# A change to a kernel

A Trainium2 kernel in raw Bass. Each change is traced through the code before it is run; then its result is given, and at the end why.

## The inputs

From the reference program:

~~~python
D_MODEL = 1024
BATCH = 1
SEQ = 2048
DEPTH = 1
CHUNK = 64
Q_BLOCK = 128
D_MIX = D_MODEL
D_ATTN = D_MIX // 2
D_RWKV = D_MIX - D_ATTN
DH_A = 64
DV_A = 2 * DH_A
H_A = D_ATTN // DV_A
ROT_DIM = DH_A // 4
ROPE_THETA = 500000.0
QK_NORM_EPS = 1e-6
SUBLN_EPS = 1e-5
RWKV_HEAD = 64
H_R = D_RWKV // RWKV_HEAD
DECAY_LORA = 64
AAA_LORA = 64
GATE_LORA = 128
LN_X_EPS = 64e-5
RWKV_COLS = 3 * D_RWKV + DECAY_LORA + AAA_LORA + GATE_LORA
D_IN = 3 * D_ATTN + RWKV_COLS
N_GROUPS = 4
EXPERTS_PER_GROUP = 8
N_EXPERTS = N_GROUPS * EXPERTS_PER_GROUP
TOP_K = 2
D_EXPERT = 512
MOE_BLOCK = 128
NORM_EPS = 1e-6
kernel_name = 'hymba_diffattn_rwkv7_hmoe_block'
_drawn_inputs = setup_inputs
def setup_inputs(seed: int = 0) -> dict:
    key = jax.random.key(seed)
    ks = iter(jax.random.split(key, 32))
    f32 = jnp.float32
    L = DEPTH
    nrm = lambda shape, sc: jax.random.normal(next(ks), shape, f32) * sc
    uni = lambda shape, lo, hi: jax.random.uniform(next(ks), shape, f32, lo, hi)
    return {
        'x': nrm((BATCH, SEQ, D_MODEL), 1.0),
        'ln1_g': 1.0 + nrm((L, D_MODEL), 0.02),
        'w_in': nrm((L, D_MODEL, D_IN), D_MODEL ** -0.5),
        'q_norm_g': 1.0 + nrm((L, DH_A), 0.02),
        'k_norm_g': 1.0 + nrm((L, DH_A), 0.02),
        'lambda_q1': nrm((L, DH_A), 0.1),
        'lambda_k1': nrm((L, DH_A), 0.1),
        'lambda_q2': nrm((L, DH_A), 0.1),
        'lambda_k2': nrm((L, DH_A), 0.1),
        'subln_g': 1.0 + nrm((L, DV_A), 0.02),
        'shift_mu': uni((L, RWKV_COLS), 0.0, 1.0),
        'w0': uni((L, D_RWKV), -6.5, -1.5),
        'w_lora_up': nrm((L, DECAY_LORA, D_RWKV), 0.1),
        'a0': nrm((L, D_RWKV), 0.1),
        'a_lora_up': nrm((L, AAA_LORA, D_RWKV), AAA_LORA ** -0.5),
        'g_lora_up': nrm((L, GATE_LORA, D_RWKV), GATE_LORA ** -0.5),
        'k_k': 0.85 + nrm((L, D_RWKV), 0.02),
        'k_a': 1.0 + nrm((L, D_RWKV), 0.02),
        'r_k': nrm((L, D_RWKV), 0.1),
        'ln_x_g': 1.0 + nrm((L, D_RWKV), 0.02),
        'ln_x_b': nrm((L, D_RWKV), 0.02),
        'w_out': nrm((L, D_MIX, D_MODEL), D_MIX ** -0.5),
        'ln2_g': 1.0 + nrm((L, D_MODEL), 0.02),
        'w_router_group': nrm((L, D_MODEL, N_GROUPS), D_MODEL ** -0.5),
        'b_router_group': nrm((L, N_GROUPS), 0.01),
        'w_router_expert': nrm((L, D_MODEL, N_EXPERTS), D_MODEL ** -0.5),
        'b_router_expert': nrm((L, N_EXPERTS), 0.01),
        'w_exp_gate': nrm((L, N_EXPERTS, D_MODEL, D_EXPERT), D_MODEL ** -0.5),
        'w_exp_up': nrm((L, N_EXPERTS, D_MODEL, D_EXPERT), D_MODEL ** -0.5),
        'w_exp_down': nrm((L, N_EXPERTS, D_EXPERT, D_MODEL), D_EXPERT ** -0.5),
    }
def setup_inputs(seed=0):
    import zlib
    import numpy as np
    out = dict(_drawn_inputs(seed))
    spreads = {}
    factors = {'k_norm_g': 8.992,
     'lambda_q1': 64.0,
     'w_lora_up': 2.739,
     'a0': 2.672,
     'k_k': 10.58,
     'k_a': 3.524,
     'ln_x_g': 9.498,
     'ln_x_b': 3.942,
     'b_router_group': 18.569,
     'b_router_expert': 13.527,
     'q_norm_g': 2.687,
     'lambda_k2': 3.045,
     'subln_g': 4.393,
     'ln2_g': 3.472}
    for name, (base, spread) in spreads.items():
        noise = np.random.default_rng([zlib.crc32(name.encode()), seed]).standard_normal(out[name].shape)
        drawn = base * np.exp(spread * noise) if base else spread * noise
        out[name] = __import__('jax').numpy.asarray(drawn.astype(out[name].dtype))
    for name, factor in factors.items():
        out[name] = (out[name] * factor).astype(out[name].dtype)
    return out
~~~

## The kernel

This version passes the check below. Parts that the changes do not touch are left out, as marked.

~~~python
from contextlib import ExitStack
import concourse.bass as bass
from concourse import mybir
import numpy as np
F32 = mybir.dt.float32
I32 = mybir.dt.int32
U32 = mybir.dt.uint32
ACT = mybir.ActivationFunctionType
ALU = mybir.AluOpType
AX = mybir.AxisListType.X
P = 128
D = 1024
S = 2048
KC = D // P
GT = 256
NG = S // GT
NT = S // P
# ... lines 18 to 21 left out
NPAIR = 4
C = 64
NCH = S // C
CPG = GT // C
ROW = 5 * C + 1
# ... lines 27 to 30 left out
BT = 64
NB = 2 * S // BT + 2 * NE
# ... lines 33 to 39 left out
PC_N = 60
class Pool:
    def __init__(self, nc, ctx, tag):
        self.nc, self.ctx, self.tag = nc, ctx, tag
    def sb(self, name, shape, dt=F32):
        return self.ctx.enter_context(self.nc.sbuf_tensor(f"{self.tag}_{name}", shape, dt))
    def ps(self, name, shape, dt=F32):
        return self.ctx.enter_context(self.nc.psum_tensor(f"{self.tag}_{name}", shape, dt))
    def sem(self, name):
        return self.ctx.enter_context(self.nc.semaphore(f"{self.tag}_{name}"))
class Count:
    def __init__(self, sem, turn, per):
        self.sem, self.turn, self.per, self.n = sem, turn, per, 0
# ... lines 53 to 75 left out
for _p in range(NPAIR):
# ... lines 77 to 83 left out
ORDER_A = [x for j in range(NM) for x in AUX_A[j]]
ORDER_D = [x for j in range(NM) for x in AUX_D[j]]
NA, ND = len(ORDER_A), len(ORDER_D)
# ... lines 87 to 102 stand in the diff
        reset = m.sb("reset", [P, GT])
        stat = m.sb("stat", [P, 3, XT])
# ... lines 105 to 120 left out
        st = m.sb("st", [P, CPG, ROW])
# ... lines 122 to 130 left out
        big = [m.ps(f"big{i}", [P, 512]) for i in range(2)]
        aux_a = [m.ps(f"aux_a{i}", [P, 512]) for i in range(2)]
# ... lines 133 to 138 stand in the diff
        s_x = [m.sem(f"x{i}") for i in range(XT)]
        s_cs = m.sem("cs")
        s_rms = m.sem("rms")
        s_rstd = m.sem("rstd")
        s_xs = m.sem("xs")
# ... lines 144 to 166 left out
        s_dve = m.sem("dve")
        o_st, o_bon, o_g, o_q, o_v = (m.sem(n) for n in ("o_st", "o_bon", "o_g", "o_q", "o_v"))
        block = ctx.enter_context(nc.Block())
        w_v = io["w_in"][0].rearrange("(k p) n -> p k n", p=P)
# ... lines 171 to 183 left out
        def _(sp):
            def weights(n):
                for c0, c1 in SHARES[n]:
                    sp.dma_start(w_in[:, :, c0:c1], w_v[:, :, c0:c1]).then_inc(s_w[n], 16)
            sp.dma_start(xt[:, 0, :], io["x"][0:P, :]).then_inc(s_x[0], 16)
            sp.dma_start(cols[:, :], io["cols"]).then_inc(s_first, 16)
            sp.dma_start(ident[:, :], io["c_ident"]).then_inc(s_first, 16)
# ... lines 191 to 193 left out
                weights(n)
            for dst, src in aux:
# ... lines 196 to 201 stand in the diff
            with sp.Fori(0, NG) as g:
                sp.wait_ge(s_qo, 8 * g + 1)
                sp.dma_start(cosin[:, :, :], io["c_cosin"][:, :, bass.ds(g * GT, GT)]).then_inc(s_cs, 16)
                for j, (kind, i) in enumerate(MAIN):
# ... lines 206 to 209 left out
                    for what, p in AUX_A[j]:
                        if what == "g":
                            sp.wait_ge(s_aa_free, NA * g + ORDER_A.index((what, p)) + 3)
                            sp.dma_start(dr["g"][p, :, bass.ds(g * GT, GT)], gout[:, :]).then_inc(o_g, 16)
                        if what == "kk":
                            sp.wait_ge(s_prep, 4 * g + p + 2)
                            sp.dma_start(dr["chunks"][bass.ds(g * CPG, CPG), :, p, :].rearrange("c p n -> p c n"),
                                         st[:, :, :]).then_inc(o_st, 16)
                    for what, p in AUX_D[j]:
                        if what == "bonus":
                            sp.wait_ge(s_ad_free, ND * g + ORDER_D.index((what, p)) + 3)
                            sp.dma_start(dr["bonus"][p, :, bass.ds(g * GT, GT)], bon[:, :]).then_inc(o_bon, 16)
                    for p in TURNS[j]:
# ... lines 223 to 225 left out
                        sp.dma_start(dr["qk"][HEADS[p], :, bass.ds(g * GT, GT)], qo[:, :]).then_inc(o_q, 16)
                    if kind == "v":
                        sp.wait_ge(s_evac, NM * g + j + 3)
                        sp.dma_start(dr["v"][bass.ds(g * GT + i * P, P), :], vo[:, :]).then_inc(o_v, 16)
            for sem, n in ((o_g, 4), (o_st, 4), (o_bon, 4), (o_q, 6), (o_v, XT)):
# ... lines 231 to 236 stand in the diff
                pool.wait_ge(s_cs, 16 * g + 16)
                for p in range(8):
# ... lines 239 to 304 left out
        def _(act):
# ... lines 306 to 326 left out
            with act.Fori(0, NG) as g:
                ch = Count(s_act, g + 1, XT)
                na = 0
                for j, (kind, i) in enumerate(MAIN):
# ... lines 331 to 360 left out
                    for what, p in AUX_A[j]:
                        act.wait_ge(s_aa, NA * g + na + 1)
                        src = aux_a[na % 2][:, 0:GT]
# ... lines 364 to 379 left out
        def _(dve):
# ... lines 381 to 389 left out
            dve.tensor_scalar(ncol[:, 8:12], cols[:, PC_KA:PC_KA + 4], -1.0, 1.0, ALU.mult, ALU.add).then_inc(s_ncol, 1)
# ... lines 391 to 394 left out
            def scale_xT(g, half, t):
                dve.wait_ge(s_tp, XT * g + t + 1)
                dve.tensor_tensor(xnT[:, half, :, t * P:(t + 1) * P], tp[:, :, :],
                                  wide(cols[:, PC_LN1:PC_LN1 + KC], P), ALU.mult).then_inc(s_xnT, 1)
            def group(g, half):
# ... lines 400 to 403 left out
                for j, (kind, i) in enumerate(MAIN):
# ... lines 405 to 408 left out
                    if kind == "mix":
                        u = ubuf[:, j % 2, :]
                        if j < 2:
                            dst = lo[:, j, :]
                        else:
                            dst = krv[:, (j - 2) // 3 % 2, (j - 2) % 3, :]
# ... lines 415 to 428 left out
                    for what, p in AUX_A[j]:
                        ready = NA * g + ORDER_A.index((what, p)) + 3
                        if what == "kk":
                            k, r, v = (krv[:, p % 2, n, :] for n in range(3))
                            dve.wait_ge(s_aa_free, ready)
# ... lines 434 to 446 left out
                            dve.tensor_copy(st[:, :, 5 * C:5 * C + 1], chunked(dec[:, 0, :])[:, :, C - 1:C]).then_inc(s_prep, 1)
                        if what == "norm":
                            dve.wait_ge(s_aa_free, ready)
# ... lines 450 to 453 left out
                    for what, p in AUX_D[j]:
                        dve.wait_ge(s_ad, ND * g + nd + 1)
                        src = aux_d[nd % 2][:, 0:GT]
                        nd += 1
                        dve.wait_ge(o_bon, 64 * g + 16 * p + 16)
                        dve.tensor_tensor(bon[:, :], src, krv[:, p % 2, 2, :], ALU.mult).then_inc(s_ad_free, 1)
# ... lines 460 to 508 left out
def attention_steps():
    steps = []
    for k in range(NU + LAG + 3):
# ... lines 512 to 526 left out
        if 0 <= k - LAG - 3 < NU:
            u = k - LAG - 3
# ... lines 529 to 543 stand in the diff
        pd = m.sb("pd", [P, 4, SEG])
        tt = m.sb("tt", [P, 2, SEG])
# ... lines 546 to 549 left out
        cf = m.sb("cf", [P, RE, 2, 4])
        small = m.sb("small", [P, 4, 2])
# ... lines 552 to 558 stand in the diff
        s_ldv = [m.sem(f"ldv{x}") for x in range(2)]
        s_sc = m.sem("scores")
# ... lines 561 to 571 left out
        s_dve = m.sem("dve")
# ... lines 573 to 578 left out
        def _(sp):
            def load(h):
                x = h % 2
                after(sp, s_sc, NU_H * (h - 1))
                if h > 0:
                    sp.dma_start(qT[x][:, :], dr["qk"][h]).then_inc(s_ld[x], 16)
                    sp.dma_start(kT[x][:, :], dr["qk"][h + H_A]).then_inc(s_ld[x], 16)
# ... lines 586 to 599 stand in the diff
                    h, i, w = t // NT, t % NT, width(u)
                    if u == first_unit(h * NT) and h > 0:
                        pe.wait_ge(s_ld[h % 2], 32 * ((h + 1) // 2))
# ... lines 603 to 657 left out
        def _(pool):
            for kind, u in STEPS:
                if kind == "scale":
                    (t, s), w = UNITS[u], width(u)
                    pool.wait_ge(s_cf, t + 1)
                    after(pool, s_pd, u - 1)
                    pool.tensor_scalar(tt[:, u % 2, 0:w], e[:, u % RE, 1, 0:w], cf[:, t % RE, 1, s:s + 1], None,
# ... lines 665 to 671 stand in the diff
            dve.tensor_reduce(lam[:, 0:2], pairs[:, :, 0, :], AX, ALU.add).then_inc(s_lam, 1)
            dve.wait_ge(s_lam, 4)
# ... lines 674 to 678 left out
            ch = Count(s_dve, 0, 5 * NT * H_A)
            for kind, u in STEPS:
# ... lines 681 to 708 left out
                if kind == "out":
                    t = u
                    dve.wait_ge(s_pv, last_unit(t) + 1)
                    h, i = t // NT, t % NT
                    dve.tensor_copy(keep["o"][:, i, h * P:(h + 1) * P], op[t % 2][:, 0:P]).then_inc(s_o, 1)
            ch.end("attend, VectorE")
PE_TURN = (("s1", 0), ("gl", 3), ("r5", 1), ("gbk", 3), ("bk", 2), ("r1", 2), ("s2", 0), ("r2", 2), ("s3", 0), ("v", 2), ("r6", 1),
           ("r3q", 2), ("r3l", 2), ("r7", 1), ("y1", 0), ("r4", 2), ("y2", 0), ("r8", 1), ("s0", 1))
ACT_TURN = (("s1", 0), ("r5", 1), ("bk", 2), ("r1", 2), ("sa", 0), ("r2", 2), ("v", 2), ("r3l", 2), ("r7", 1), ("y", 0))
DVE_TURN = (("gl", 3), ("gbk", 3), ("sa", 0), ("r2", 2), ("s3", 0), ("r6", 1), ("st", 0), ("r3q", 2), ("r4", 2), ("r8", 1))
AHEAD = 3
RINGS = {"gl": 3, "g": 4, "tbk": 3, "sv": 3}
LOADS = 5
# ... lines 722 to 735 stand in the diff
        tbk = [m.sb(f"tbk{n}", [P, 2, NPAIR, C]) for n in range(RINGS["tbk"])]
        sv = [m.sb(f"sv{n}", [P, NPAIR, 2 * C]) for n in range(RINGS["sv"])]
        w2 = [m.sb(f"w2{n}", [P, NPAIR, 3 * C]) for n in range(2)]
        q5 = [m.sb(f"q5{n}", [P, NPAIR, C]) for n in range(2)]
        state = [m.sb(f"state{n}", [P, NPAIR, C]) for n in range(2)]
        w4 = m.sb("w4", [P, NPAIR, 2, C])
        l8 = m.sb("l8", [P, NPAIR, C])
        q0, q1, q2, q3 = (m.sb(f"q{n}", [P, NPAIR, C]) for n in range(4))
        ty = [m.sb(f"ty{n}", [P, NPAIR, 2 * C]) for n in range(2)]
        sa0 = m.sb("sa0", [P, NPAIR, C])
# ... lines 746 to 752 stand in the diff
        s_dve = m.sem("dve")
        s_init = m.sem("init")
        s_w0 = m.sem("w0_done")
        block = ctx.enter_context(nc.Block())
        on_pe, on_act, on_dve = counts(PE_TURN), counts(ACT_TURN), counts(DVE_TURN)
# ... lines 758 to 763 stand in the diff
            return p % 2 == 0
        def whole(couple):
            return couple.rearrange("p a n -> p (a n)").rearrange("p (r q n) -> p r q n", r=2, q=NPAIR)
        def keys(couple):
            return couple.rearrange("p (r a) n -> p r (a n)", r=2)[:, :, 0:NPAIR * C]
# ... lines 769 to 772 left out
        def banks(k):
            a, b, c, d = 0, 1, 2, 3
            for _ in range(k + AHEAD):
                a, b, c, d = d, a, b, c
# ... lines 777 to 792 stand in the diff
                pool.wait_ge(s_dve, on_dve["gbk", c])
                for h in range(2):
                    rows = HALVES[h]
                    ins = pool.tensor_tensor(split(w2[c % 2][rows, :, W0]), g[c % RINGS["g"]][rows, :, 2 * h:2 * h + 2, LO],
                                             eye[rows, :].unsqueeze(1).unsqueeze(1).broadcast_to([C, 2, 2, C]), ALU.add)
                ins.then_inc(s_w0, 1)
        @block.tensor
        def _(pe):
# ... lines 801 to 812 left out
            def b_of(p):
                return slice(2 * C, 3 * C) if p < 2 else slice(3 * C, 4 * C)
# ... lines 815 to 821 stand in the diff
                        pe.wait_ge(s_dve, on_dve["st", S_ - 1])
                    pe.wait_ge(s_pe, on_pe["s0", S_])
                    for p, r, f, t, u, j in by_features():
# ... lines 825 to 831 stand in the diff
                        ins = product(bb[t, j, LO], xn[f, p, A], xn[f, p, b_of(p)])
                    ins.then_inc(s_pe, 1)
                if live(B_):
                    pe.wait_ge(s_dve, on_dve["r4", B_])
# ... lines 836 to 840 left out
                    for p, r, f, t, u, j in by_features():
                        product(bc[f, p, LO], q2[t, j, :], eye[t, :])
                        ins = product(bc[f, p, HI], l[t, j, 1, :], q2[t, j, :])
                    ins.then_inc(s_pe, 1)
                if live(N_):
                    for p, r, f, t, u, j in by_features():
                        ins = product(whole(bd)[:, r, p, :], xn[f, p, BK], xn[f, p, AR])
                    ins.then_inc(s_pe, 1)
                if live(A_):
                    if live(N_):
                        pe.wait_ge(s_dve, on_dve["gl", N_])
                    else:
                        pe.wait_ge(s_dve, on_dve["r8", S_])
                    for p, r, f, t, u, j in by_features():
                        ins = product(keys(bb)[:, r, p * C:(p + 1) * C], xa[f, p, BK], eye[f, :])
                    ins.then_inc(s_pe, 1)
                    pe.wait_ge(s_dve, on_dve["gbk", A_])
# ... lines 858 to 868 left out
                    ins.then_inc(s_pe, 1)
                if live(S_):
                    pe.wait_ge(s_dve, on_dve["r8", S_])
# ... lines 872 to 874 left out
                    ins.then_inc(s_pe, 1)
                if live(A_):
                    pe.wait_ge(s_act, on_act["r1", A_])
                    pe.wait_ge(s_w0, A_ + 1)
                    if live(N_):
                        pe.wait_ge(s_dve, on_dve["gbk", N_])
# ... lines 881 to 889 left out
                    ins.then_inc(s_pe, 1)
                if live(S_):
                    pe.wait_ge(s_act, on_act["sa", S_])
                    pe.wait_ge(s_dve, on_dve["sa", S_])
                    for p, r, f, t, u, j in by_features():
                        ins = product(ba[f, p, LO], tbk[S_ % RINGS["tbk"]][:, r, p, :], sv[S_ % RINGS["sv"]][:, p, features(r)])
                    ins.then_inc(s_pe, 1)
                if live(A_):
# ... lines 898 to 900 left out
                    ins.then_inc(s_pe, 1)
                if live(B_):
# ... lines 903 to 907 left out
                    ins.then_inc(s_pe, 1)
                if live(A_):
                    pe.wait_ge(s_dve, on_dve["r2", A_])
# ... lines 911 to 913 left out
                    ins.then_inc(s_pe, 1)
                    if live(S_):
                        pe.wait_ge(s_dve, on_dve["s3", S_])
                    for p, r, f, t, u, j in by_tokens():
                        ins = product(ba[t, j, LO], w4[t, j, 0, :], w4[t, j, 1, :])
                    ins.then_inc(s_pe, 1)
                if live(B_):
                    pe.wait_ge(s_dve, on_dve["r6", B_])
# ... lines 922 to 925 left out
                    ins.then_inc(s_pe, 1)
                if live(S_):
# ... lines 928 to 931 left out
                    ins.then_inc(s_pe, 1)
                if live(A_):
                    pe.wait_ge(s_dve, on_dve["r3q", A_])
# ... lines 935 to 937 left out
                    ins.then_inc(s_pe, 1)
                if live(S_):
                    pe.wait_ge(s_pe, on_pe["y1", S_])
                    for p, r, f, t, u, j in by_features():
                        ins = product(bb[f, p, LO], sv[S_ % RINGS["sv"]][:, p, features(r)], gs[:, r, p, HI], False, not first(p))
                    ins.then_inc(s_pe, 1)
                if live(B_):
                    pe.wait_ge(s_act, on_act["r7", B_])
                    if not live(A_) and live(S_):
                        pe.wait_ge(s_dve, on_dve["s3", S_])
                    for p, r, f, t, u, j in by_features():
                        ins = product(ba[t, j, LO], ty[1][f, p, LO], ty[1][f, p, HI])
                    ins.then_inc(s_pe, 1)
                    pe.wait_ge(s_act, on_act["v", B_])
                    if live(A_):
                        pe.wait_ge(s_dve, on_dve["r4", A_])
                    for p, r, f, t, u, j in by_tokens():
# ... lines 955 to 961 stand in the diff
        @block.scalar
        def _(act):
            def copy(name, c, *pairs, after=None):
                act.wait_ge(s_pe, on_pe[after or name, c])
                for dst, src in pairs:
                    ins = act.activation(dst, src, ACT.Copy)
                ins.then_inc(s_act, 1)
            def turn(k):
                S_, B_, A_ = k, k + 1, k + 2
# ... lines 971 to 982 left out
                if live(A_):
                    act.wait_ge(s_dve, on_dve["r2", A_])
# ... lines 985 to 995 left out
        def _(dve):
            def add(name, c, new, src, old):
                dve.wait_ge(s_pe, on_pe[name, c])
                dve.tensor_tensor(new[:, :, :], src, old[:, :, :], ALU.add).then_inc(s_dve, 1)
            def turn(k):
                S_, B_, A_, N_ = k, k + 1, k + 2, k + 3
                ba, bb, bc, bd = banks(k)
                if live(N_):
                    dve.wait_ge(s_pe, on_pe["gl", N_])
                    dve.tensor_tensor(gl[N_ % RINGS["gl"]][:, :, :, :], bb[:, :, LO].unsqueeze(2).broadcast_to([P, NPAIR, 3, C]),
                                      mgl[:, :, :].unsqueeze(1).broadcast_to([P, NPAIR, 3, C]), ALU.mult).then_inc(s_dve, 1)
                    dve.wait_ge(s_pe, on_pe["gbk", N_])
# ... lines 1008 to 1011 left out
                    ins.then_inc(s_dve, 1)
                if live(S_):
                    low = HALVES[1]
                    dve.wait_ge(s_pe, on_pe["s2", S_])
                    dve.tensor_copy(sv[S_ % RINGS["sv"]][low, 2:4, :].rearrange("p q (r n) -> p r q n", r=2),
                                    split(ba[low, :, LO])).then_inc(s_dve, 1)
                if live(A_):
                    dve.wait_ge(s_pe, on_pe["r2", A_])
                    dve.tensor_tensor(q0[:, :, :], bd[:, :, HI], w2[A_ % 2][:, :, W0], ALU.add).then_inc(s_dve, 1)
                if live(S_):
                    add("s3", S_, ds_, ba[:, :, LO], state[S_ % 2])
                if live(B_):
                    add("r6", B_, q3, bc[:, :, LO], q2)
# ... lines 1025 to 1031 stand in the diff
                    add("r3q", A_, q1, bd[:, :, LO], q0)
                    dve.wait_ge(s_dve, on_dve["r3q", A_])
                    add("r4", A_, q2, bd[:, :, LO], q1)
                if live(B_):
# ... lines 1036 to 1042 stand in the diff
class Early:
    def __init__(self, nc, io, dr, keep, ctx):
        m = Pool(nc, ctx, "me")
        self.dr, self.blank = dr, io["c_blank"]
        self.before = m.sb("before", [P, P])
# ... lines 1048 to 1050 left out
        self.w_out = keep["w_out"]
        self.w_rt = m.sb("w_rt", [P, KC, 4 + NE])
        self.b_rt = m.sb("b_rt", [P, 4 + NE])
        self.cols = keep["cols"]
        self.subln = m.sb("subln", [P, P])
        self.ident = keep["ident"]
        self.mean2 = m.sb("mean2", [P, P])
        self.giota = m.sb("giota", [P, NE])
        self.eiota = m.sb("eiota", [P, NE])
        self.bg = m.sb("bg", [P, 2, 2, NPAIR, GT])
# ... lines 1061 to 1068 stand in the diff
        self.n_const = 16 * len(self.consts)
        self.w_v = io["w_out"][0].rearrange("(k p) n -> p k n", p=P)
    def load_bg(self, sp, T):
        for n, src in enumerate((self.dr["bonus"], self.dr["g"])):
            sp.dma_start(self.bg[:, T % 2, n], src[:, :, T * GT:(T + 1) * GT].rearrange("a p n -> p a n"))\
                .then_inc(self.s_bg[T % 2], 16)
    def ahead(self, sp):
# ... lines 1076 to 1084 stand in the diff
        self.io = io
        self.wgu = [res[:, c:c + 2 * KC * DE].rearrange("p (k a n) -> p k a n", k=KC, a=2) for c in (0, 2 * NT * DA)]
# ... lines 1087 to 1090 left out
    def gate_up(self, sp, e, x):
        for n, src in enumerate((self.io["w_exp_gate"], self.io["w_exp_up"])):
            sp.dma_start(self.wgu[x][:, :, n, :], src[0, e].rearrange("a (k p) n -> p (a k) n", p=P)).then_inc(self.s_wi[x], 16)
    def down(self, sp, e, x):
        sp.dma_start(self.wd[x], self.io["w_exp_down"][0, e].rearrange("a (k p) n -> p (a k) n", p=P)).then_inc(self.s_wo[x], 16)
def merge(nc, io, dr, keep, early, weights):
    with ExitStack() as ctx:
        m = Pool(nc, ctx, "mg")
        w_out, w_rt, b_rt, cols, subln, ident, mean2, giota, eiota, bg = (
            early.w_out, early.w_rt, early.b_rt, early.cols, early.subln, early.ident, early.mean2, early.giota,
            early.eiota, early.bg)
        s_const, s_wout, s_bg, N_CONST = early.s_const, early.s_wout, early.s_bg, early.n_const
        before, ones, caps, bnum = early.before, early.ones, early.caps, early.bnum
        y, o_all = keep["y"], keep["o"]
        rec, slot = keep["rec"], keep["slot"]
# ... lines 1106 to 1115 left out
        st = m.sb("st", [P, 3, XT])
# ... lines 1117 to 1135 left out
        whole = m.sb("whole", [P, 2, NE], I32)
# ... lines 1137 to 1186 left out
        def _(sp):
# ... lines 1188 to 1190 left out
            def turn(i, x, prep, mean, main, late):
# ... lines 1192 to 1203 left out
                for t in range(XT):
# ... lines 1205 to 1210 left out
                    sp.dma_start(dr["hn"][rows, :], hn[:, t, :]).then_inc(o_hn[t], 16)
# ... lines 1212 to 1221 left out
        def _(pool):
            pool.iota(ids[:, :], [[P, NT]], base=0, channel_multiplier=1).then_inc(s_ids, 1)
            pool.wait_ge(s_ids, 1)
            pool.tensor_scalar(rec[:, :, :, 0], wide(ids[:, :], 2), 0.0, None, ALU.add).then_inc(s_tok, 1)
            pool.wait_ge(s_tok, 1)
            pool.wait_ge(early.s_blank, 16)
            for tile in range(NT):
                pool.wait_ge(s_place, tile + 1)
                for n in range(2):
                    pool.indirect_dma_start(dr["table"], bass.IndirectOffsetOnAxis(slot[:, tile, n:n + 1], 0),
                                            rec[:, tile, n, :], None).then_inc(o_sc, 16)
            pool.wait_ge(o_sc, 16 * 2 * NT)
# ... lines 1234 to 1239 left out
        def _(pe):
            def project_tile(i, x, t, between=None):
                T = 2 * i + x
                tok = slice(t * P, (t + 1) * P)
                if T == 0:
                    pe.wait_ge(s_wout, 16)
# ... lines 1246 to 1261 left out
            def rank(tile):
                pe.wait_ge(s_picked, min(tile // 2 * 2 + 2, NT) if tile < NT - 2 else tile + 1)
# ... lines 1264 to 1286 left out
            def averages(out_sem, src):
# ... lines 1288 to 1320 left out
            pe.wait_ge(s_const, N_CONST)
            turns(pe, turn)
            pe.wait_ge(s_seen, NT + 1)
            pe.matmul(pr[:, 256:256 + NE], ones[:, :], seen[:, NT % 3, :], start=True, stop=True).then_inc(s_count, 1)
        @block.scalar
        def _(act):
            def square_h(tile, t):
                act.wait_ge(s_h, tile + 2)
                act.activation(hsq[:, :], hb[:, t, :], ACT.Square, accum_out=st[:, 0, t:t + 1]).then_inc(s_hsq, 1)
# ... lines 1330 to 1332 left out
            def norm_h(i, x, t):
# ... lines 1334 to 1336 left out
                act.activation(hn[:, t, :], hb[:, t, :], ACT.Copy, scale=st[:, 2, t:t + 1]).then_inc(s_hn, 1)
# ... lines 1338 to 1375 left out
            act.wait_ge(s_const, N_CONST)
# ... lines 1377 to 1379 left out
        def _(dve):
# ... lines 1381 to 1393 left out
            def invert_sd(tile, t):
                dve.wait_ge(s_hsd, tile + 1)
                dve.reciprocal(st[:, 2, t:t + 1], st[:, 1, t:t + 1]).then_inc(s_rstd, 1)
# ... lines 1397 to 1462 left out
            def turn(i, x, prep, mean, main, late):
# ... lines 1464 to 1514 left out
                if prep:
# ... lines 1516 to 1521 left out
                    dve.tensor_tensor(mix[:, z, NPAIR:, :], yf, bg[:, z, 1], ALU.mult).then_inc(s_mix, 1)
# ... lines 1523 to 1536 left out
            dve.wait_ge(s_const, N_CONST)
            turns(dve, turn)
            list_blocks()
def experts(nc, io, dr, keep, weights):
    with ExitStack() as ctx:
        m = Pool(nc, ctx, "ex")
        wgu, wd, s_wi, s_wo = weights.wgu, weights.wd, weights.s_wi, weights.s_wo
        ident, cols = keep["ident"], keep["cols"]
        HD = D // 2
        HE = DE // 2
        tb, s_tb = keep["tb"], keep["s_tb"]
# ... lines 1548 to 1554 left out
        xf = m.sb("xf", [P, HD])
        xb = m.sb("xb", [P, HD])
# ... lines 1557 to 1560 left out
        acc = [m.sb(f"acc{x}", [P, HD]) for x in range(2)]
        yb = [m.sb(f"yb{x}", [P, HD]) for x in range(2)]
        px = m.ps("px", [P, 4, P])
        pgu = m.ps("pgu", [P, 2, HE])
# ... lines 1565 to 1571 stand in the diff
        s_idx = m.sem("idx_done")
        s_ida = m.sem("ida_done")
        s_idy = m.sem("idy_done")
        s_xf = m.sem("xf")
# ... lines 1576 to 1586 left out
        o_y = m.sem("o_y")
# ... lines 1588 to 1592 left out
        def blocks_of(eng, v):
            n = eng.value_load(keep["blocks"][0:1, 0, bass.ds(v, 1)], min_val=2, max_val=S // BT + 1)
            first = eng.value_load(keep["blocks"][0:1, 1, bass.ds(v, 1)], min_val=0, max_val=NB - 2)
# ... lines 1596 to 1599 left out
        def _(sp):
            def refill(i, q):
                n, first = blocks_of(sp, 4 * i + q - 2)
                sp.wait_ge(s_pgu, first + n)
                weights.gate_up(sp, bass.ds(EPG * q + i, 1), q % 2)
                sp.wait_ge(s_py, first + n)
# ... lines 1606 to 1615 left out
        def _(pool):
# ... lines 1617 to 1628 left out
            def rows_acc(b, x):
# ... lines 1630 to 1632 left out
                pool.indirect_dma_start(acc[x][:, :], None, out2, bass.IndirectOffsetOnAxis(ida[:, 0:1], 0),
                                        bounds_check=LAST, oob_is_err=False).then_inc(s_acc[x], 16)
            def scatter(b, x):
                pool.wait_ge(o_y, 16 * b + 32)
# ... lines 1637 to 1639 left out
                pool.sem_inc(s_apart, 1)
                pool.wait_ge(s_yb, b + 2)
# ... lines 1642 to 1654 stand in the diff
            next_x(1)
            pool.wait_ge(s_acc[0], 16)
# ... lines 1657 to 1668 left out
            pool.wait_ge(o_y, 32 * more + 64)
# ... lines 1670 to 1672 left out
        def _(pe):
# ... lines 1674 to 1715 left out
            for n in range(2):
                pe.wait_ge(s_te, n + 1)
                pe.transpose(ptab[:, n, 0, 0:P], te[:, n].rearrange("p h t -> p (h t)"), ident[:, :]).then_inc(s_pte, 1)
                pe.wait_ge(s_tg, n + 1)
                pe.transpose(ptab[:, n, 1, 0:P], tg[:, n].rearrange("p h t -> p (h t)"), ident[:, :]).then_inc(s_ptg, 1)
# ... lines 1721 to 1727 left out
            with pe.Fori(0, NE // 2 - 1) as i:
                for x in range(2):
                    n, first = blocks_of(pe, 2 * i + x)
# ... lines 1731 to 1733 left out
            n, first = blocks_of(pe, 2 * i)
            rest(i, 0, n, first)
            turn(i, 0, n, first)
            n, first = blocks_of(pe, 2 * i + 1)
# ... lines 1738 to 1742 left out
        def _(act):
# ... lines 1744 to 1749 left out
            for n in range(2):
                act.wait_ge(s_tb[n], 16)
                act.activation(tg[:, n], middle(tb[:, n, :, 1], PARTS), ACT.Copy).then_inc(s_tg, 1)
# ... lines 1753 to 1767 left out
        def _(dve):
            gain = cols[:, PC_LN2:PC_LN2 + KC].rearrange("p (h k) -> p k h", h=2)
            def copy_x():
                dve.tensor_tensor(xT[:, :, :].rearrange("p k (h t) -> p k h t", t=BT),
                                  px[:, :, :].rearrange("p k (h t) -> p k h t", t=BT),
                                  gain.unsqueeze(3).broadcast_to([P, 4, 2, BT]), ALU.mult).then_inc(s_xT, 1)
# ... lines 1774 to 1778 left out
            def add(b, x, turn):
                dve.wait_ge(s_py, b + 1)
                dve.wait_ge(s_acc[x], 16 * turn + 16)
# ... lines 1782 to 1791 stand in the diff
                for h in range(PARTS):
                    ins = dve.tensor_scalar(te[:, n, h, :], tb[:, n, :, 0], float(PARTS), float(h), ALU.mult, ALU.add)
                ins.then_inc(s_te, 1)
# ... lines 1795 to 1800 stand in the diff
            gated(0)
            more = pairs(dve)
# ... lines 1803 to 1809 left out
def build(nc, io, out):
    def scratch(name, shape, dt=F32):
        return nc.dram_tensor(name, shape, dt).ap()
    dr = {
        "qk": scratch("qk_s", [8, P, S]), "v": scratch("v_s", [S, DA]),
        "chunks": scratch("chunks_s", [NCH, P, NPAIR, ROW]),
        "hn": scratch("hn_s", [S, D]), "table": scratch("table_s", [TABLE, 2]), "spare": scratch("spare_s", [2, P, 1]),
        "bonus": scratch("bonus_s", [NPAIR, P, S]), "g": scratch("g_s", [NPAIR, P, S]),
    }
    io["out"] = out
    with ExitStack() as ctx:
        m = Pool(nc, ctx, "keep")
        keep = {
            "rec": m.sb("rec", [P, NT, 2, 2]),
            "slot": m.sb("slot", [P, NT, 2], U32),
            "seat": m.sb("seat", [P, 2], U32),
# ... lines 1826 to 1845 stand in the diff
    half = 8
    inv = np.float32(500000.0) ** (-np.arange(0, 16, 2, dtype=np.float32) / np.float32(16))
# ... lines 1848 to 1855 left out
    ones2 = np.kron(np.eye(2), np.ones((64, 64))).astype(np.float32)
    mask = np.zeros((P, 2, P), np.float32)
# ... lines 1858 to 1864 left out
    mgbk = np.concatenate([np.stack([mgb, mgk], 1)[:C], np.stack([mgk, mgb], 1)[C:]])
    mgl = np.stack([one((col < row) & (row // 16 == col // 16)),
# ... lines 1867 to 1880 left out
def kernel(**inputs):
# ... lines 1882 to 1899 left out
    lams = np.stack([np.asarray(inputs[n])[0] for n in ("lambda_q1", "lambda_k1", "lambda_q2", "lambda_k2")])
# ... lines 1901 to 1903 left out
    io = {n: nc.dram_tensor(f"in_{n}", a.shape, mybir.dt.from_np(a.dtype), kind="ExternalInput").ap()
# ... lines 1905 to 1909 left out
~~~

## The check

Each version is built for the chip and then run in the instruction-level simulator with its race detector on. The run must end, and the outputs must be finite and agree with the reference within bounds. A version can fail by a data race, a semaphore race, a deadlock, NaN or inf, wrong values, a read of memory that it has not written, or a refusal by the build. The simulator fills memory that was never written with NaN and refuses most reads of bytes that still belong to an earlier tile. The race detector takes semaphore waits and drains, with what follows from them, as order. Queue order serves between TensorE's matmuls and transposes, except in the row-tile case below; on another engine it does not order a compute instruction's write after an earlier compute instruction's read, whatever the distance. It also counts as data races, when nothing orders them, two engines on one PSUM bank and 32-partition quadrant, reads included; two matmuls from different row tiles of one tiling mode into one bank and quadrant; and two Pool instructions in which different Q7 cores both read or both write the same 16 partitions, the cores being counted from each operand's start partition. A wait on an engine's compute instruction covers its earlier compute instructions. Most reads of SBUF or PSUM bytes last written under another tensor's name are refused, padding included.

## Change 1, to the kernel above

~~~diff
--- before.py
+++ after.py
@@ -87,16 +87,15 @@
 EXCHANGE = list(range(8, 16)) + list(range(0, 8)) + list(range(16, 32))
 X_SQUARE, X_SCALE, X_TURN = {17: 0, 20: 1}, {18: 0, 21: 1}, {19: 0, 22: 1}
 XT = GT // P
-def project(nc, io, dr, first_head):
+def project(nc, io, dr, keep):
     with ExitStack() as ctx:
         m = Pool(nc, ctx, "pj")
+        ident, cols, first_head = keep["ident"], keep["cols"], keep["first_head"]
         w_in = m.sb("w_in", [P, KC, N_IN])
         xnT = m.sb("xnT", [P, 2, KC, GT])
         xt = m.sb("xt", [P, XT, D])
         junk = m.sb("junk", [P, D])
-        ident = m.sb("ident", [P, P])
         ones2 = m.sb("ones2", [P, P])
-        cols = m.sb("cols", [P, PC_N])
         ncol = m.sb("ncol", [P, 14])
         loras = m.sb("loras", [P, 2, DA])
         cosin = m.sb("cosin", [P, 2, GT])
@@ -133,6 +132,7 @@
         aux_d = [m.ps(f"aux_d{i}", [P, 512]) for i in range(2)]
         s_first = m.sem("first")
         s_aux = m.sem("aux")
+        s_later = m.sem("later")
         s_w = [m.sem(f"w{n}") for n in range(4)]
         s_eps, s_warm = m.sem("eps_done"), m.sem("warm")
         s_ncol = m.sem("ncol")
@@ -196,6 +196,8 @@
                 sp.dma_start(dst, src).then_inc(s_aux, 16)
             for n in range(2, 4):
                 weights(n)
+            for dst, src in ((keep["lams"][:, :, :], io["lams"]), (keep["mask"][:, :, :], io["c_mask"])):
+                sp.dma_start(dst, src).then_inc(s_later, 16)
             for t in range(XT):
                 sp.wait_ge(s_tp, t + 1)
                 sp.dma_start(xt[:, t, :], io["x"][GT + t * P:GT + (t + 1) * P, :]).then_inc(s_x[t], 16)
@@ -231,6 +233,7 @@
                 sp.wait_ge(sem, 16 * n * NG + 16)
             for t in range(XT):
                 sp.wait_ge(s_x[t], 16 * NG + 32)
+            sp.wait_ge(s_later, 32)
         @block.gpsimd
         def _(pool):
             with pool.Fori(0, NG) as g:
@@ -529,15 +532,13 @@
             t, s = UNITS[u]
             steps += [("values", u)] + ([("out", t)] if u == last_unit(t) else [])
     return steps
-def attend(nc, io, dr, keep):
+def attend(nc, io, dr, keep, seam):
     with ExitStack() as ctx:
         m = Pool(nc, ctx, "at")
         qT = [keep["first_head"][:, 0, :], m.sb("qT1", [P, S])]
         kT = [keep["first_head"][:, 1, :], m.sb("kT1", [P, S])]
         vh = [m.sb(f"vh{x}", [P, NT, P]) for x in range(2)]
-        ident = m.sb("ident", [P, P])
-        mask = m.sb("mask", [P, 2, P])
-        lams = m.sb("lams", [P, 4, 64])
+        ident, mask, lams = keep["ident"], keep["mask"], keep["lams"]
         lam = m.sb("lam", [P, 8])
         sign = m.sb("sign", [P, 2])
         e = m.sb("e", [P, RE, 2, SEG])
@@ -552,7 +553,6 @@
         sc = [m.ps(f"sc{n}", [P, 2, SEG]) for n in range(2)]
         ptp = [m.ps(f"ptp{n}", [P, SEG]) for n in range(2)]
         op = [m.ps(f"op{n}", [P, 512]) for n in range(2)]
-        s_const = m.sem("const")
         s_sign = m.sem("sign_done")
         s_lam = m.sem("lam_chain")
         s_ld = [m.sem(f"ld{x}") for x in range(2)]
@@ -586,14 +586,15 @@
                 after(sp, s_pv, NU_H * (h - 1))
                 sp.dma_start(vh[x][:, :, :], dr["v"][:, h * P:(h + 1) * P].rearrange("(t p) n -> p t n", p=P))\
                     .then_inc(s_ldv[x], 16)
-            for dst, src in ((lams[:, :, :], io["lams"]), (mask[:, :, :], io["c_mask"]), (ident[:, :], io["c_ident"])):
-                sp.dma_start(dst, src).then_inc(s_const, 16)
             load(0)
             for h in range(1, H_A):
                 load(h)
+                if h == 1:
+                    for dst, src in ((seam["eye"][:, :], io["c_eye"]), (seam["mgbk"][:, :, :], io["c_mgbk"]),
+                                     (seam["mgl"][:, :, :], io["c_mgl"]), (seam["cin"][:, :, :], dr["chunks"][0])):
+                        sp.dma_start(dst, src).then_inc(seam["s_ready"], 16)
         @block.tensor
         def _(pe):
-            pe.wait_ge(s_const, 48)
             for kind, u in STEPS:
                 if kind == "scores":
                     t, s = UNITS[u]
@@ -665,7 +666,6 @@
                                        ALU.mult).then_inc(s_t, 1)
         @block.vector
         def _(dve):
-            dve.wait_ge(s_const, 48)
             pairs = lams[:, :, :].rearrange("p (a b) n -> p a b n", b=2)
             dve.tensor_tensor(pairs[:, :, 0, :], pairs[:, :, 0, :], pairs[:, :, 1, :], ALU.mult).then_inc(s_lam, 2)
             dve.wait_ge(s_lam, 2)
@@ -722,14 +722,11 @@
 def counts(turn):
     order = [(name, k + ahead) for k in range(-AHEAD, NCH) for name, ahead in turn if 0 <= k + ahead < NCH]
     return {key: n + 1 for n, key in enumerate(order)}
-def recur(nc, io, dr, keep, ahead):
+def recur(nc, io, dr, keep, early, seam):
     with ExitStack() as ctx:
         m = Pool(nc, ctx, "rw")
         cin = [m.sb(f"cin{n}", [P, NPAIR, ROW]) for n in range(LOADS)]
-        eye = m.sb("eye", [P, C])
-        mgbk = m.sb("mgbk", [P, 2, 2 * C])
-        mgl = m.sb("mgl", [P, 3, C])
-        ident = m.sb("ident", [P, P])
+        eye, mgbk, mgl, ident = seam["eye"], seam["mgbk"], seam["mgl"], keep["ident"]
         gl = [m.sb(f"gl{n}", [P, NPAIR, 3, C]) for n in range(RINGS["gl"])]
         old = keep["first_head"].rearrange("p a s -> p (a s)").rearrange("p (n r q c) -> p n r q c", n=4, r=2, q=NPAIR)
         g = [old[:, n] for n in range(RINGS["g"])]
@@ -746,7 +743,6 @@
         ds_ = m.sb("ds", [P, NPAIR, C])
         y = keep["y"]
         ps = [m.ps(f"ps{n}", [P, NPAIR, 4 * C]) for n in range(4)]
-        s_const = m.sem("const")
         s_ld = [m.sem(f"ld{n}") for n in range(LOADS)]
         s_pe = m.sem("pe")
         s_act = m.sem("act")
@@ -758,6 +754,8 @@
         HALVES = [slice(0, C), slice(C, P)]
         LO, HI, PAIR = slice(0, C), slice(C, 2 * C), slice(0, 2 * C)
         W0, PAIR2 = slice(2 * C, 3 * C), slice(2 * C, 4 * C)
+        def chunk(c):
+            return seam["cin"] if c == 0 else cin[(c - 1) % LOADS]
         def live(c):
             return 0 <= c < NCH
         def first(p):
@@ -777,16 +775,16 @@
             return ps[a], ps[b], ps[c], ps[d]
         @block.sync
         def _(sp):
-            for dst, src in ((eye[:, :], io["c_eye"]), (mgbk[:, :, :], io["c_mgbk"]), (mgl[:, :, :], io["c_mgl"]),
-                             (ident[:, :], io["c_ident"])):
-                sp.dma_start(dst, src).then_inc(s_const, 16)
-            for c in range(LOADS):
-                sp.dma_start(cin[c][:, :, :], dr["chunks"][c]).then_inc(s_ld[c], 16)
-            ahead(sp)
-            for c in range(LOADS, NCH):
+            for c in range(1, 1 + LOADS):
+                sp.dma_start(chunk(c)[:, :, :], dr["chunks"][c]).then_inc(s_ld[(c - 1) % LOADS], 16)
+            early.ahead(sp)
+            sp.wait_ge(s_pe, on_pe["y1", 0])
+            sp.wait_ge(s_dve, on_dve["st", 0])
+            early.load_w_out(sp)
+            for c in range(1 + LOADS, NCH):
                 sp.wait_ge(s_pe, on_pe["y1", c - LOADS])
                 sp.wait_ge(s_dve, on_dve["st", c - LOADS])
-                sp.dma_start(cin[c % LOADS][:, :, :], dr["chunks"][c]).then_inc(s_ld[c % LOADS], 16)
+                sp.dma_start(chunk(c)[:, :, :], dr["chunks"][c]).then_inc(s_ld[(c - 1) % LOADS], 16)
         @block.gpsimd
         def _(pool):
             for c in range(NCH):
@@ -815,7 +813,7 @@
             def turn(k):
                 S_, B_, A_, N_ = k, k + 1, k + 2, k + 3
                 ba, bb, bc, bd = banks(k)
-                xs, xa, xn = cin[S_ % LOADS], cin[A_ % LOADS], cin[N_ % LOADS]
+                xs, xa, xn = chunk(S_), chunk(A_), chunk(N_)
                 ga, gn, gs = (g[c % RINGS["g"]] for c in (A_, N_, S_))
                 if live(S_):
                     if S_ > 0:
@@ -825,7 +823,8 @@
                         ins = product(ba[t, j, LO], xs[f, p, A], state[S_ % 2][f, p, :], False, not first(p))
                     ins.then_inc(s_pe, 1)
                 if live(N_):
-                    pe.wait_ge(s_ld[N_ % LOADS], 16 * (N_ // LOADS) + 16)
+                    if N_ > 0:
+                        pe.wait_ge(s_ld[(N_ - 1) % LOADS], 16 * ((N_ - 1) // LOADS) + 16)
                     if live(k):
                         pe.wait_ge(s_dve, on_dve["r8", k])
                     for p, r, f, t, u, j in by_features():
@@ -955,7 +954,7 @@
                         ins = product(bd[t, j, LO], g[B_ % RINGS["g"]][u, r, p, LO], sv[B_ % RINGS["sv"]][u, p, features(r)],
                                       first(p), False)
                     ins.then_inc(s_pe, 1)
-            pe.wait_ge(s_const, 64)
+            pe.wait_ge(seam["s_ready"], 64)
             pe.wait_ge(s_init, 1)
             for k in range(-AHEAD, NCH):
                 turn(k)
@@ -1025,7 +1024,7 @@
                 if live(S_):
                     dve.wait_ge(s_dve, on_dve["s3", S_])
                     dve.tensor_tensor(state[1 - S_ % 2][:, :, :], ds_[:, :, :],
-                                      cin[S_ % LOADS][:, :, 5 * C:5 * C + 1].broadcast_to([P, NPAIR, C]), ALU.mult)\
+                                      chunk(S_)[:, :, 5 * C:5 * C + 1].broadcast_to([P, NPAIR, C]), ALU.mult)\
                         .then_inc(s_dve, 1)
                 if live(A_):
                     dve.wait_ge(s_dve, on_dve["r2", A_])
@@ -1036,7 +1035,7 @@
                     dve.wait_ge(s_dve, on_dve["r6", B_])
                     add("r8", B_, q5[B_ % 2], ba[:, :, LO], q3)
             dve.memset(state[0][:, :, :], 0.0).then_inc(s_init, 1)
-            dve.wait_ge(s_const, 64)
+            dve.wait_ge(seam["s_ready"], 64)
             for k in range(-AHEAD, NCH):
                 turn(k)
 NEG = -1e30
@@ -1061,8 +1060,7 @@
         self.s_const, self.s_wout, self.s_blank = m.sem("const"), m.sem("wout"), m.sem("blank")
         self.s_bg = [m.sem(f"bg_ld{x}") for x in range(2)]
         self.consts = [(self.w_rt[:, :, :], io["w_rt"]),
-                       (self.b_rt[:, :], io["b_rt"]), (self.cols[:, :], io["cols"]), (self.subln[:, :], io["subln"]),
-                       (self.ident[:, :], io["c_ident"]), (self.mean2[:, :], io["c_mean2"]),
+                       (self.b_rt[:, :], io["b_rt"]), (self.subln[:, :], io["subln"]), (self.mean2[:, :], io["c_mean2"]),
                        (self.giota[:, :], io["c_giota"]), (self.eiota[:, :], io["c_eiota"]),
                        (self.before[:, :], io["c_before"]), (self.ones[:, :], io["c_ones"]),
                        (self.caps[:, :, :], io["c_caps"]), (self.bnum[:, :], io["c_bnum"])]
@@ -1076,9 +1074,10 @@
         sp.dma_start(self.dr["table"].rearrange("(p n) w -> p (n w)", p=P), self.blank).then_inc(self.s_blank, 16)
         for dst, src in self.consts:
             sp.dma_start(dst, src).then_inc(self.s_const, 16)
-        sp.dma_start(self.w_out[:, :, :], self.w_v).then_inc(self.s_wout, 16)
         for T in range(2):
             self.load_bg(sp, T)
+    def load_w_out(self, sp):
+        sp.dma_start(self.w_out[:, :, :], self.w_v).then_inc(self.s_wout, 16)
 class Weights:
     def __init__(self, nc, io, res, ctx):
         m = Pool(nc, ctx, "ew")
@@ -1565,7 +1564,7 @@
         phT = m.ps("phT", [P, 512])
         py = m.ps("py", [P, 512])
         ptab = m.ps("ptab", [P, 2, 2, 512])
-        s_clear = m.sem("clear")
+        s_clear, s_cleared = m.sem("clear"), m.sem("cleared")
         s_te, s_tg = m.sem("te_done"), m.sem("tg_done")
         s_pte, s_ptg = m.sem("pte_done"), m.sem("ptg_done")
         s_rows, s_gates = m.sem("rows_done"), m.sem("gates_done")
@@ -1642,13 +1641,16 @@
                 pool.sem_inc(s_apart, 1)
                 pool.indirect_dma_start(out2, bass.IndirectOffsetOnAxis(idy[:, 0:1], 0), yb[x][:, :], None,
                                         bounds_check=LAST, oob_is_err=False).then_inc(o_y, 16)
+            pool.memset(xf[:, :], 0.0)
+            pool.memset(xb[:, :], 0.0).then_inc(s_clear, 1)
             pool.wait_ge(s_clear, 1)
-            for n in range(2):
-                pool.dma_start(dr["spare"][n], acc[0][:, 0:1]).then_inc(o_y, 16)
             pool.wait_ge(s_rows, 1)
             for b, (to, sem) in enumerate(((xf, s_xf), (xb, s_x))):
                 pool.indirect_dma_start(to[:, :], None, hn2, bass.IndirectOffsetOnAxis(rows[:, b:b + 1], 0),
                                         bounds_check=LAST, oob_is_err=False).then_inc(sem, 16)
+            pool.wait_ge(s_cleared, 1)
+            for n in range(2):
+                pool.dma_start(dr["spare"][n].rearrange("p o -> o p"), acc[0][0:1, 0:P]).then_inc(o_y, 16)
             pool.wait_ge(s_rows, 2)
             next_x(0)
             rows_acc(0, 0)
@@ -1782,10 +1784,6 @@
                 dve.wait_ge(o_y, 16 * b + 16)
                 dve.scalar_tensor_tensor(yb[x][:, :], py[:, :], gates[:, bass.ds(b, 1)], acc[x][:, :],
                                          ALU.mult, ALU.add).then_inc(s_yb, 1)
-            for buf in acc:
-                dve.memset(buf[:, :], 0.0)
-            dve.memset(xf[:, :], 0.0)
-            dve.memset(xb[:, :], 0.0).then_inc(s_clear, 1)
             dve.sem_inc(s_yb, 1)
             for n in range(2):
                 dve.wait_ge(s_tb[n], 16)
@@ -1795,6 +1793,9 @@
             for n in range(2):
                 dve.wait_ge(s_pte, n + 1)
                 dve.tensor_copy(rows[:, n * P:(n + 1) * P], ptab[:, n, 0, 0:P]).then_inc(s_rows, 1)
+            for buf in acc:
+                ins = dve.memset(buf[:, :], 0.0)
+            ins.then_inc(s_cleared, 1)
             dve.wait_ge(s_gates, 2)
             dve.wait_ge(s_px, 1)
             copy_x()
@@ -1826,20 +1827,27 @@
             "blocks": m.sb("blocks", [P, 2, NE], I32),
             "turns": m.sb("turns", [P, 1], I32),
             "first_head": m.sb("first_head", [P, 2, S]),
+            "ident": m.sb("ident", [P, P]),
+            "cols": m.sb("cols", [P, PC_N]),
+            "mask": m.sb("mask", [P, 2, P]),
+            "tb": m.sb("tb", [P, 2, BT, 2]),
         }
-        project(nc, io, dr, keep["first_head"])
-        keep["ident"], keep["cols"] = m.sb("ident", [P, P]), m.sb("cols", [P, PC_N])
+        keep["lams"] = keep["tb"].rearrange("p a n w -> p (a n w)").rearrange("p (a n) -> p a n", a=4)
+        project(nc, io, dr, keep)
         res = m.sb("res", [P, 2 * NT * DA + KC * D])
         keep["o"] = res[:, 0:NT * DA].rearrange("p (t n) -> p t n", n=DA)
         keep["y"] = res[:, NT * DA:2 * NT * DA].rearrange("p (a s) -> p a s", s=S)
         keep["w_out"] = res[:, 2 * NT * DA:].rearrange("p (k n) -> p k n", k=KC)
-        keep["tb"] = m.sb("tb", [P, 2, BT, 2])
         keep["s_tb"] = [m.sem(f"tb{n}") for n in range(2)]
         weights = Weights(nc, io, res, ctx)
         with ExitStack() as inner:
-            attend(nc, io, dr, keep)
+            first = Pool(nc, inner, "seam")
+            seam = {"eye": first.sb("eye", [P, C]), "mgbk": first.sb("mgbk", [P, 2, 2 * C]),
+                    "mgl": first.sb("mgl", [P, 3, C]), "cin": keep["w_out"].rearrange("p k n -> p (k n)")[:, 0:NPAIR * ROW].rearrange("p (a n) -> p a n", a=NPAIR),
+                    "s_ready": first.sem("ready")}
+            attend(nc, io, dr, keep, seam)
             early = Early(nc, io, dr, keep, inner)
-            recur(nc, io, dr, keep, early.ahead)
+            recur(nc, io, dr, keep, early, seam)
             merge(nc, io, dr, keep, early, weights)
         experts(nc, io, dr, keep, weights)
 def constants():
~~~

### Trace

1. Hunks in order.
 - `project` takes `keep`. Its `ident`, `cols` and `first_head` come from there.
 - New semaphore `s_later`.
 - SP loads `keep["lams"]` and `keep["mask"]` on `s_later`, and waits 32 at the end.
 - `attend` takes `ident`, `mask`, `lams` from `keep`; `s_const` and its two waits of 48 go.
 - SP in `attend` loads `seam` `eye`, `mgbk`, `mgl`, `cin` on `seam["s_ready"]` at h == 1.
 - `recur`: constants from `seam`, `chunk(c)` for `cin[c % LOADS]`, `s_ld` arithmetic shifted by one, waits of 64 on `s_ready`, `early.load_w_out` after chunk 0.
 - `Early`: `cols` and `ident` leave `consts`; `w_out` gets its own method.
 - `experts`: `xf`, `xb` memsets move to Pool; `acc` memsets move later on VectorE with `s_cleared`; the spare DMAs move and read `acc[0][0:1, 0:P]`.
 - `build`: `ident`, `cols`, `mask`, `tb` allocated before `project`; `lams` is a view of `tb`; `seam` is built.

2. `ident` and `cols`. SP writes them with `sp.dma_start(cols[:, :], io["cols"]).then_inc(s_first, 16)` and the same for `ident`. The names now mean the `keep` tensors, which are never freed before `experts`. Later stages read the same names, so no bytes change owner. `Early` sets `self.ident = keep["ident"]` and `self.cols = keep["cols"]`, both already filled. `n_const = 16 * len(self.consts)` follows the shorter list, so `wait_ge(s_const, N_CONST)` is still reachable. Closed.

3. `lams` as a view. `tb` is [P, 2, 64, 2], 256 floats per partition; the view is [P, 4, 64], also 256, F32, contiguous. The later loads of `tb` belong to `s_tb`. Can VectorE's in-place `pairs` product in `attend` meet one? `s_tb` exists only after `project`, and the table it reads is built in `merge`, two blocks on. The name of the bytes stays `keep_tb`. Closed.

4. Removed waits of 48 in `attend`. Who orders the DMAs of `mask`, `lams` and `ident` before PE and VectorE? SP ends `project` with `sp.wait_ge(s_later, 32)`: two DMAs at 16, so 32 means both landed. `ident` is covered by `s_first`, waited on inside `project` in lines left out. From SP to the other engines the order rests on the end of the Block. That the Block end orders engines is shown by head 0: `if u == first_unit(h * NT) and h > 0` means PE reads `first_head` in `attend` with no wait at all, though another engine wrote it in `project`. Closed by that.

5. `s_ready`. Four DMAs, 64 in all, one wait level. `range(1, H_A)` is 1..3, so h == 1 happens once. `load(1)` has `after(sp, s_sc, 0)`, so SP is not held long. The semaphore lives in `inner`, outliving `attend`. PE and VectorE wait 64 in `recur`. Pool reads `eye` after `pool.wait_ge(s_dve, on_dve["gbk", c])`, and VectorE's first such increment follows its own wait of 64, so Pool is covered through it. The source `dr["chunks"][0]` was stored under `o_st`, and SP waited on that at the end of `project`. Closed.

6. `seam["cin"]` lies in `keep["w_out"]`: 4 * 321 = 1284 of 8192 floats. `attend` writes `keep["o"]`, `res` columns 0..8191; `keep["y"]` takes 8192..16383; `w_out` begins at 16384. No overlap. `weights.wgu[1]` covers this area too, but its refills come after `w_out` is used. All accesses carry the name of `res`, so the rule on another tensor's name is not met.

7. Overwriting chunk 0. `early.load_w_out(sp)` comes after `wait_ge(s_pe, on_pe["y1", 0])` and `wait_ge(s_dve, on_dve["st", 0])`. Are these the last readers? PE reads `xn` at k = -3, `xa` at k = -2 and `xs` at k = 0 in `s1` and `y1`; VectorE reads column 5C in `st`. The same pair frees every other slot, and a wait on an engine's compute instruction covers its earlier compute instructions. PE also waited 64 on `s_ready`, so the DMA write of `w_out` follows the DMA write of `cin`. `merge` waits `s_wout` 16 before projecting. Closed.

8. Slots. Initial loads are c = 1..5 into slots 0..4. c = 6 goes to slot 0 after `y1` 1 and `st` 1, which is chunk 1's slot. Last, c = 31: slot 0, waits on 26, whose slot is 25 % 5 = 0. Semaphore: N = 1 waits 16 on `s_ld[0]`; N = 6 waits 32; N = 31 waits 16*6+16 = 112, seven loads (1, 6, 11, 16, 21, 26, 31). N = 0 has no `s_ld` wait and uses `s_ready`. Each later load waits for reads that follow the previous wait on that semaphore, so no two loads share a level. Negative c gives a valid index and `live` skips the use.
 Does SP deadlock? It waits for chunk 0 with chunks 1..5 already issued; turn k = 0 needs chunk 3 at most. It does not.

9. `experts`, clears. Pool writes `xf` then `xb` and waits `s_clear` 1, which covers both, before gathering. Both memsets run over all partitions in separate buffers, so no two Q7 cores share 16 partitions. Operands are SBUF, legal for GpSimd. `s_clear` still gets one increment.

10. `s_cleared`. VectorE sets it after both `rows` copies; those need `s_pte`, which needs `s_te` and PE, none of which needs Pool's later code. Pool waits on `s_rows` 1, gathers, then on `s_cleared`: no cycle. `rows_acc(0, 0)` comes after that wait, so both `acc` memsets are ordered before the gathers.

11. Spare DMAs. The destination is [1, P] after the rearrange, the source `acc[0][0:1, 0:P]` is [1, 128]; the shapes agree. They give `o_y` 32 as before. Can `rows_acc(0, 0)` overwrite `acc[0]` while they read? The gather writes the whole of `acc[0]`, and SWDGE issue order is no completion order. The deciding lines of `rows_acc` and `next_x` are left out. Both calls still follow the two DMAs, and as far as the print shows, the former spare reads also overlapped this gather; no printed wait between those was removed that concerned `o_y`. So the hazard is neither created nor shown here. VectorE's wait `16 * b + 16` gates only `yb`, and the last Pool wait `32 * more + 64` still counts the same 32.

12. Space. In `project` only `mask` (1 KiB) and `tb` (1 KiB) are added. The total cannot be formed, as its buffers are partly left out. In `attend` `seam` adds 2 KiB and about 1.5 KiB goes, as `mask` only moves to `keep`; `recur` loses its `ident`.

13. Weighing. No printed line gives a fault. The riskiest new access is the `w_out` load over chunk 0, closed by the `y1` 0 and `st` 0 waits; next is the constants without `s_const`, closed by `sp.wait_ge(s_later, 32)` and the Block end. Remaining doubt is the unseen space total and the unseen lines of `rows_acc`. The forecast is a pass.

Verdict before the run: it passes the check (chance of passing: 86 in 100).

### Result

The version failed with a data race.

~~~text
RaceCondition: Single-core race (core 0)
WRITE(ex_acc0) without proper synchronization with prior op READ(ex_acc0) that updates ex_o_y to 32, but this WRITE only waited on ex_o_y >= 0. Both are SDMA packets (numbered per (queue, engine) ring, over the whole run, in the order their producers registered them): prior is packets on SWDGE queue 0 (qPoolDynamic) engines 0,1,2,3,4,5,6,7,8,9,10,11,12,13,14,15 (#37 on engine 0); current is packets on SWDGE queue 0 (qPoolDynamic) engines 0,1,2,3,4,5,6,7,8,9,10,11,12,13,14,15 (#39 on engine 0): the two DMAs spray these bytes over their engines differently (or the simulator does not know which e [cut]
Prior Instruction I-19957 :  PL DMACopy out=[dt.float32@spare_s_set+128:[[8, 16], [1, 1], [1, 8]]] in=[dt.float32@ex_acc0_set:[[512, 1], [8, 16], [1, 8]]] queue=qPoolDynamic mode=Copy oob_is_err=True cce_op=AluOpType.bypass single_packet=False ant_dge_precooked=False  update:S[ex_o_y]+=16
Current Instruction I-19974 :  PL DMACopy out=[dt.float32@ex_acc0_set:[[512, 128], [1, 512]]] in=[dt.float32@out_0_set:[[512, 4096], [1, 512]], dt.uint32@ex_ida_set:[[1, 128], [1, 1]], R[Pool_val_4095_19972]] queue=qPoolDynamic mode=Copy oob_is_err=False cce_op=AluOpType.bypass single_packet=False ant_dge_precooked=False  update:S[ex_acc_ld0]+=16
~~~

## Trying a fix

The prior read is the second spare DMA: destination `spare_s+128`, raising `ex_o_y` to 32 (#37 on engine 0). The current write is the gather of `rows_acc(0, 0)` into all of `acc[0]` (#39), which waited on `ex_o_y` only for 0. The message is cut after naming the different spread. The change made the source `acc[0][0:1, 0:P]`: 128 floats of partition 0, split `[8, 16]` over sixteen engines. The gather writes by partition, so partition 0's write need not share a ring with each read. Ring order places a later write after an earlier read only within one ring; the former source, one float per partition, likely matched the gather's spread. Step 11 wrongly called the hazard not created. A completion wait for 32 must precede the gather; it keeps the new source and position.

~~~diff
--- before.py
+++ after.py
@@ -1654,4 +1654,5 @@
             pool.wait_ge(s_rows, 2)
             next_x(0)
+            pool.wait_ge(o_y, 32)
             rows_acc(0, 0)
             next_x(1)
~~~

Both spare DMAs add 16, so 32 is reached only when both have finished reading `acc[0]`; the gather is issued afterwards. They are issued before the wait and the scatters come later, so no deadlock or changed count follows. VectorE's first `add` waits for that gather too, hence after both increments. No space is added. A later fault in the block loop could still be hidden, but the moved clears have their own waits, so a pass is likely. Chance of passing: 88 in 100.

The patched version passed the check.

The run confirms that a wait for 32 on `o_y` before `rows_acc(0, 0)` ends the race; the patched version was not run on a chip. The patch cures the fault and gives up the overlap of the two spare DMAs with that gather. The former source `acc[0][:, 0:1]` may be another place to mend, at the cost of the new row read; at the new position it was not run. The first try's `spare_s+128` is printed as `spare_s_set+128`.

## Why change 1 failed

The deciding rule comes from the Trainium skill's DMA page: a later descriptor's completion vouches for an earlier one's read only within one engine's queue, and nothing orders the engines against each other. The old source lay over the same partitions as the gather's rows, so each read and the row that overwrites it likely fell to one engine; and the old reads were issued ahead of the `xb` gather on the same queue, whose full count `next_x(0)` waits for on `s_x`, a cover that the move behind the gathers took away.

On a chip the unordered read is real by that page, but it could only put gathered values into `spare` instead of zeros. No printed line reads `spare`, so harm to the outputs is not settled (not run).

The trace in hindsight. Step 11 asked the right question, whether `rows_acc(0, 0)` can overwrite `acc[0]` during the reads, then closed it with "the former spare reads also overlapped this gather". That gave the new source and position the protection of the old ones. The step compared only the shapes of source and destination and never asked which engine moves which bytes.

Step 11 was right that lines of `rows_acc` and `next_x` which could hold a wait on `o_y` are left out. The message settles that point: the gather waited on `ex_o_y` only for 0. The first wait printed on `o_y` in Pool's code, `pool.wait_ge(o_y, 16 * b + 32)` in `scatter`, gates the scatter and not this gather; the patched version adds the wait that was missing. Step 11 was right that issue order is not completion order. Step 13 then ranked the `w_out` load as riskiest and reduced this place to a remaining doubt.

To carry over. When a DMA's access pattern changes so that its bytes may be spread over the engines differently, as here from a column over partitions to a row in one partition, recheck every later DMA that overwrites the bytes it reads: same-queue order of read before write holds only where the same engine handles both, otherwise a completion wait, or on Pool an explicit drain, is needed.
